# Inverse norms of the second token tile sent through DRAM rows, and the last output unit evacuated in two column halves

A Trainium2 kernel in Tile, reviewed for correctness before it was run.

## The reference

~~~python
import jax, jax.numpy as jnp
from jax import lax
import numpy as np
D_MODEL = 1024
BATCH = 1
SEQ = 2048
DEPTH = 1
CONV_WIDTH = D_MODEL
CONV_K = 3
N_Q_HEADS = 16
N_KV_HEADS = 4
HEAD_DIM = 64
ATTN_WIDTH = N_Q_HEADS * HEAD_DIM
KV_WIDTH = N_KV_HEADS * HEAD_DIM
WINDOW = 128
BLOCK = 128
N_BRANCHES = 2
EPS = 1e-6
NEG_INF = -1e30
IN_SIZES = (CONV_WIDTH, CONV_WIDTH, CONV_WIDTH, CONV_WIDTH,
            ATTN_WIDTH, KV_WIDTH, KV_WIDTH, ATTN_WIDTH,
            N_BRANCHES * D_MODEL)
IN_COLS = sum(IN_SIZES)
SPLIT_POINTS = tuple(int(c) for c in np.cumsum(IN_SIZES)[:-1])
kernel_name = "hybrid_shortconv_swa_sink_gated_block"
def rms_norm(x, g):
    xf = x.astype(jnp.float32)
    y = xf * lax.rsqrt(jnp.mean(xf * xf, axis=-1, keepdims=True) + EPS)
    return (y * g.astype(jnp.float32)).astype(x.dtype)
def causal_depthwise_conv(u, w):
    s = u.shape[1]
    up = jnp.pad(u, ((0, 0), (CONV_K - 1, 0), (0, 0)))
    y = up[:, 0:s] * w[0]
    for k in range(1, CONV_K):
        y = y + up[:, k:k + s] * w[k]
    return y
def sliding_window_attention(q, k, v, sinks):
    b, s = q.shape[0], q.shape[1]
    nb = s // BLOCK
    g = N_Q_HEADS // N_KV_HEADS
    qb = q.reshape(b, nb, BLOCK, N_KV_HEADS, g, HEAD_DIM)
    def band(t):
        tb = t.reshape(b, nb, BLOCK, N_KV_HEADS, HEAD_DIM)
        prev = jnp.pad(tb[:, :-1], ((0, 0), (1, 0), (0, 0), (0, 0), (0, 0)))
        return jnp.concatenate([prev, tb], axis=2)
    kb, vb = band(k), band(v)
    scale = HEAD_DIM ** -0.5
    scores = jnp.einsum('bnqhgd,bnkhd->bnhgqk', qb.astype(jnp.float32),
                        kb.astype(jnp.float32)) * scale
    blk = jnp.arange(nb)[:, None, None]
    q_pos = blk * BLOCK + jnp.arange(BLOCK)[None, :, None]
    k_pos = (blk - 1) * BLOCK + jnp.arange(2 * BLOCK)[None, None, :]
    diff = q_pos - k_pos
    valid = (diff >= 0) & (diff < WINDOW) & (k_pos >= 0)
    scores = jnp.where(valid[None, :, None, None], scores, NEG_INF)
    sink = sinks.astype(jnp.float32).reshape(N_KV_HEADS, g)[None, None, :, :, None, None]
    m = jnp.maximum(jnp.max(scores, axis=-1, keepdims=True), sink)
    p = jnp.exp(scores - m)
    p = p / (jnp.sum(p, axis=-1, keepdims=True) + jnp.exp(sink - m))
    out = jnp.einsum('bnhgqk,bnkhd->bnqhgd', p.astype(v.dtype), vb)
    return out.reshape(b, s, ATTN_WIDTH)
def hybrid_layer(x, norm_g, w_in, conv_w, q_norm_g, k_norm_g, sinks,
                 w_conv_out, w_attn_out, gate_b, w_out):
    b, s, _ = x.shape
    h = rms_norm(x, norm_g)
    u = jnp.einsum('bsd,dc->bsc', h, w_in)
    v_c, b_c, c_c, z_c, q, k, v, z_a, gate_logits = jnp.split(u, SPLIT_POINTS, axis=-1)
    y_c = b_c * causal_depthwise_conv(c_c * v_c, conv_w)
    y_c = y_c * jax.nn.silu(z_c)
    y_a = jnp.einsum('bsc,cd->bsd', y_c, w_conv_out)
    q = rms_norm(q.reshape(b, s, N_Q_HEADS, HEAD_DIM), q_norm_g)
    k = rms_norm(k.reshape(b, s, N_KV_HEADS, HEAD_DIM), k_norm_g)
    v = v.reshape(b, s, N_KV_HEADS, HEAD_DIM)
    o = sliding_window_attention(q, k, v, sinks) * jax.nn.silu(z_a)
    y_b = jnp.einsum('bsc,cd->bsd', o, w_attn_out)
    gates = jax.nn.sigmoid(gate_logits + gate_b)
    g_a, g_b = jnp.split(gates, N_BRANCHES, axis=-1)
    merged = g_a * y_a + g_b * y_b
    return x + jnp.einsum('bsd,de->bse', merged, w_out)
def setup_inputs(seed: int = 0) -> dict:
    key = jax.random.key(seed)
    ks = jax.random.split(key, 12)
    f32 = jnp.float32
    x = jax.random.normal(ks[0], (BATCH, SEQ, D_MODEL), f32)
    norm_g = 1.0 + 0.05 * jax.random.normal(ks[1], (DEPTH, D_MODEL), f32)
    w_in = jax.random.normal(ks[2], (DEPTH, D_MODEL, IN_COLS), f32) * D_MODEL ** -0.5
    conv_w = jax.random.normal(ks[3], (DEPTH, CONV_K, CONV_WIDTH), f32) * CONV_K ** -0.5
    q_norm_g = 1.0 + 0.05 * jax.random.normal(ks[4], (DEPTH, HEAD_DIM), f32)
    k_norm_g = 1.0 + 0.05 * jax.random.normal(ks[5], (DEPTH, HEAD_DIM), f32)
    sinks = 0.5 * jax.random.normal(ks[6], (DEPTH, N_Q_HEADS), f32)
    w_conv_out = jax.random.normal(ks[7], (DEPTH, CONV_WIDTH, D_MODEL), f32) * CONV_WIDTH ** -0.5
    w_attn_out = jax.random.normal(ks[8], (DEPTH, ATTN_WIDTH, D_MODEL), f32) * ATTN_WIDTH ** -0.5
    gate_b = 0.02 * jax.random.normal(ks[9], (DEPTH, N_BRANCHES * D_MODEL), f32)
    w_out = jax.random.normal(ks[10], (DEPTH, D_MODEL, D_MODEL), f32) * D_MODEL ** -0.5
    return {"x": x, "norm_g": norm_g, "w_in": w_in, "conv_w": conv_w,
            "q_norm_g": q_norm_g, "k_norm_g": k_norm_g, "sinks": sinks,
            "w_conv_out": w_conv_out, "w_attn_out": w_attn_out,
            "gate_b": gate_b, "w_out": w_out}
def reference(x, norm_g, w_in, conv_w, q_norm_g, k_norm_g, sinks,
              w_conv_out, w_attn_out, gate_b, w_out):
    for l in range(DEPTH):
        x = hybrid_layer(x, norm_g[l], w_in[l], conv_w[l], q_norm_g[l], k_norm_g[l],
                         sinks[l], w_conv_out[l], w_attn_out[l], gate_b[l], w_out[l])
    return x
_drawn_inputs = setup_inputs
def setup_inputs(seed=0):
    import zlib
    import numpy as np
    out = dict(_drawn_inputs(seed))
    spreads = {}
    factors = {'q_norm_g': 8.0, 'k_norm_g': 8.0, 'sinks': 200.0, 'gate_b': 8.0}
    for name, (base, spread) in spreads.items():
        noise = np.random.default_rng([zlib.crc32(name.encode()), seed]).standard_normal(out[name].shape)
        drawn = base * np.exp(spread * noise) if base else spread * noise
        out[name] = __import__('jax').numpy.asarray(drawn.astype(out[name].dtype))
    for name, factor in factors.items():
        out[name] = (out[name] * factor).astype(out[name].dtype)
    return out
~~~

## The kernel before

This version passed the check below.

Parts that the change does not touch are left out, as marked.

~~~python
from contextlib import ExitStack
import concourse.bass as bass
import concourse.tile as tile
from concourse import mybir
from concourse.masks import make_identity
from concourse._compat import with_exitstack
F32 = mybir.dt.float32
F32R = mybir.dt.float32r
I32 = mybir.dt.int32
AF = mybir.ActivationFunctionType
ALU = mybir.AluOpType
AX = mybir.AxisListType
P = 128
D = 1024
KC = D // P
T = 1024
H = 512
HB = H // P
NB = T // P
NH = 16
NKV = 4
G = NH // NKV
HD = 64
UC = 256
KP = KC // 2
EPS = 1e-6
NEG = -1e30
RSQRT_MAGIC = 0x5F3759DF
WARM = 10
Q_TWO = 0
WOVEN = 4
KV_BIG, W_FROM = 2, 8
W_LOADS = 0
KV_ORDER = 0
N_TAP, N_B = 3 * KC, 2 * KC
C_B, C_Q, C_K = N_TAP, N_TAP + N_B, N_TAP + N_B + 1
C_G = C_K + 1
C_S = C_G + KC
NC = C_S + NKV * 4
NC_WIDE = 96
COL_V, COL_B, COL_C, COL_Z = 0, 1024, 2048, 3072
COL_Q, COL_K, COL_VV, COL_ZA = 4096, 5120, 5376, 5632
COL_GA, COL_GB = 6656, 7680
COLS = {"q": COL_Q, "k": COL_K, "v": COL_VV, "b": COL_B, "ga": COL_GA, "gb": COL_GB, "z": COL_Z, "za": COL_ZA}
LH, UH = slice(0, HD), slice(HD, P)
QUADS = [slice(32 * k, 32 * k + 32) for k in range(4)]
TURN_WAIT = 3
V_, F_, B_, X_, L_, O_, S_ = 4, 2, 4, 9, 10, 13, 15
HALVES = (LH, UH)
FORMS = (1, 8, 5, 6, 2, 7, 3, 4)
Q_PARTS = [1, 3, 1, 4]
Q_SUMS = [8, 7, 5, 3]
ROOT = (1, 1, 1, 0)
BY_PE = [0, 0, 0, 0]
OP_X = [1, 1, 1, 7, 7, 7, 8, 11]
OP_P = [3, 2, 3, 4, 4, 4, 5, 4]
OP_L = [7, 8, 7, 7, 8, 7, 9, 7]
OP_R = [11, 13, 13, 14, 12, 14, 11, 14]
OP_F = [10, 13, 9, 12, 12, 18, 17, 16, 16, 16, 18, 15, 21, 22, 24, 24, 13, 15, 9, 15, 25, 23, 20, 25, 14, 18, 19, 18, 29, 29, 29, 29]
OP_S = [12, 14, 13, 13, 17, 17, 19, 20, 13, 19, 18, 20, 27, 21, 23, 28]
MINUS = (1, 3, 6, 7)
OP_K = [12, 12, 18, 22, 11, 13, 19, 36, 15, 31, 26, 29, 43, 40]
SEQ0 = (
    "q0 q1 q2 q3 cv0 cv1 cv2 cv3 b0 cv4 cv5 b1 b2 cv6 cv7 b3 ga0 gb2 gb1 ga2 gb0 ga1 gb3 ga3 z0 "
    "z1 z2 z3 za0 za1 za2+za3 ya0+ya1 ya2+ya3 yb0+yb1 yb2+yb3")
SEQ1 = (
    "ga0+ga1 k q0 v q1 q2 cv0 q3 cv1 cv2 b0 cv3 ga3 b1 cv4 cv5 cv6 b2 cv7 gb1 b3 gb3 ga2 gb0 "
    "gb2 z0 z1 z2 z3 za0 za1 za2+za3 ya0+ya1 ya2+ya3 yb0+yb1 yb2+yb3")
STATS_AT = 115
STATS_STEP = 5
ORDER = (1, 5, 6, 2, 7, 3, 4)
PAIR_PIECES = ((0, 0), (0, 1), (1, 0), (1, 1), (0, 2), (1, 2), (0, 3), (1, 3))
SUM_AT = {5: 0, 6: 1, 7: 2, 4: 3}
RAW_AT = {1: (0, 0), 2: (1, 0), 3: (1, 1)}
SET_AHEAD = 3
Z_AHEAD = 2
Y_AHEAD = 4
SET_STEP = 3
H_AT = (3, 15, 28, 80)
W_AT = [18, 30, 67, 84]
ADD_WAIT = 2
K_LOAD = 4
K_WAIT = 10
H_UP = 3
SUM_WAIT = 6
# ... lines 86 to 91 left out
EVAC = {(0, 0): 3, (1, 1): 4, (0, 1): 5, (1, 0): 6}
# ... lines 93 to 105 left out
):
    nc = tc.nc
    S = x.shape[1]
    NT = S // T
    x2, out2, xt2, w_in2 = x[0], out[0], xt, w_in
    w_co, w_ao, w_o = w_conv_out, w_attn_out, w_out[0]
    consts = ctx.enter_context(tc.tile_pool(name="consts", bufs=1))
    oppool = ctx.enter_context(tc.tile_pool(name="oppool", bufs=28))
    wpool = ctx.enter_context(tc.tile_pool(name="wpool", bufs=8))
    rawpool = ctx.enter_context(tc.tile_pool(name="rawpool", bufs=4))
    big = ctx.enter_context(tc.tile_pool(name="big", bufs=19))
    upool = ctx.enter_context(tc.tile_pool(name="upool", bufs=2))
    small = ctx.enter_context(tc.tile_pool(name="small", bufs=12))
    ps_x = ctx.enter_context(tc.tile_pool(name="ps_x", bufs=2, space=bass.MemoryType.PSUM))
    ps_y = ctx.enter_context(tc.tile_pool(name="ps_y", bufs=1, space=bass.MemoryType.PSUM))
    ps_s = ctx.enter_context(tc.tile_pool(name="ps_s", bufs=1, space=bass.MemoryType.PSUM))
    ps_m = ctx.enter_context(tc.tile_pool(name="ps_m", bufs=3, space=bass.MemoryType.PSUM))
    dram = ctx.enter_context(tc.tile_pool(name="dram", bufs=1, space=bass.MemoryType.DRAM))
    def slot(shape, dt, name):
        return big.tile(shape, dt, tag="big", name=name)
    def optile(name, shape=(P, 2, H), dt=F32R):
        return oppool.tile(list(shape), dt, tag="op", name=name)
    def x_bank(name):
        return ps_x.tile([P, H], F32, tag="x", name=name)
    def mbank(name):
        return ps_m.tile([P, HB, P], F32, tag="m", name=name)
    ET = mybir.EngineType
    ctx.enter_context(tc.manual_schedule(
        engines={ET.PE, ET.Activation, ET.DVE, ET.Pool, ET.SP}))
    q2d = [[dram.tile([P, 2 * NB, 2, 2, HD], F32, name=f"q2d{t}_{j}") for j in range(NKV)]
           for t in range(NT)]
    kd = [dram.tile([NKV, P, 2, T], F32, name=f"kd{t}") for t in range(NT)]
    vd = dram.tile([NKV, HD, S // HD + 2, P], F32, name="vd")
    rkd = [None] + [dram.tile([NKV, 2 * NB, HD], F32, name=f"rkd{t}") for t in range(1, NT)]
    od = [dram.tile([KC, P, T], F32, name=f"od{t}") for t in range(NT)]
    ocd = [dram.tile([KC, P, T], F32, name=f"ocd{t}") for t in range(NT)]
    ycd = [dram.tile([KC, P, T], F32, name=f"ycd{t}") for t in range(NT)]
    hd = [None] + [dram.tile([KC, P, T], F32, name=f"hd{t}") for t in range(1, NT)]
    sd = {}
    for key in [(k, t) for t in range(NT) for k in "hca"][1:] + [("w", 0)]:
        sd[key] = dram.tile([4, KP, P, H], F32, name="sd" + "_".join(str(i) for i in key))
    yd = [dram.tile([KC, P, T], F32, name=f"yd{t}") for t in range(NT)]
    md = [dram.tile([KC, P, T], F32, name=f"md{t}") for t in range(NT)]
    gd = [[dram.tile([KC, P, T], F32, name=f"gd{t}_{i}") for i in range(2)] for t in range(NT)]
    def hs(q):
        return slice(q * H, (q + 1) * H)
    wide = consts.tile([P, NC_WIDE], F32, name="cols")
    cols, ngain = wide[:, 0:NC], wide[:, NC_WIDE - KC :]
    nc.scalar.dma_start(cols, consts_in)
    zero = slot([P, H], F32R, "zero")
    zf = zero.bitcast(F32)
    nc.vector.memset(zf, 0.0)
    seen = small.tile([P, 1], F32, tag="sx", bufs=3, name="seen")
    nc.scalar.activation(out=seen, in_=zf[:, 0:1], func=AF.Sqrt)
    ident = consts.tile([P, P], F32, name="ident")
    make_identity(nc, ident)
    ones = slot([P, P], F32, "ones")
    nc.gpsimd.memset(ones, 1.0)
    mask_f = slot([P, 2, HD], F32, "mask_f")
    for h in range(2):
        nc.gpsimd.affine_select(
            out=mask_f[:, h, :], in_=ones[:, 0:HD], pattern=[[1, HD]], compare_op=ALU.is_gt,
            fill=0.0, base=h * HD, channel_multiplier=-1)
    mask_i = consts.tile([P, HD], I32, name="mask_i")
    for h in range(2):
        nc.gpsimd.tensor_copy(mask_i[HALVES[h]], mask_f[HALVES[h], h, :])
    negc = consts.tile([P, HD], F32, name="negc")
    nc.gpsimd.memset(negc, NEG)
    sink_r = cols[:, C_S:NC].rearrange("p (j h c) -> p j h c", h=2, c=2)
    nsink_r = consts.tile([P, NKV, 2, 2], F32, name="nsink_r")
    gqk = consts.tile([P, 1], F32, name="gqk")
    hbias = consts.tile([P, 2 * KC], F32, name="hbias")
    def zero_prev():
        for j in range(NKV):
            nc.gpsimd.dma_start(vd[j, :, 0:2].rearrange("k n d -> k (n d)"), zf[LH, 0 : 2 * P])
    def prep_cols():
        nc.vector.tensor_scalar(
            out=ngain, in0=cols[:, C_G : C_G + KC], scalar1=-1.0, scalar2=None, op0=ALU.mult)
        nc.vector.tensor_scalar(
            out=gqk, in0=cols[:, C_Q : C_Q + 1], scalar1=cols[:, C_K : C_K + 1],
            scalar2=HD ** -0.5, op0=ALU.mult, op1=ALU.mult)
        nc.vector.tensor_scalar(
            out=hbias, in0=cols[:, C_B:C_Q], scalar1=0.5, scalar2=None, op0=ALU.mult)
        nc.vector.tensor_scalar(
            out=nsink_r, in0=sink_r, scalar1=-1.0, scalar2=None, op0=ALU.mult)
    def tap(i, c):
        return cols[:, i * KC + c : i * KC + c + 1]
    halo = consts.tile([P, KC, 2], F32, name="halo")
    class Woven:
        def __init__(self):
            self.steps, self.inside = [], False
        def one(self):
            if self.steps and not self.inside:
                self.inside = True
                self.steps.pop(0)()
                self.inside = False
        def chain(self, *steps):
            left = list(steps)
# ... lines 204 to 213 left out
        def __getattr__(self, name):
            f = getattr(nc.vector, name)
            def g(*args, **kw):
                r = f(*args, **kw)
# ... lines 218 to 221 left out
    def rsqrt(a, n, name, src, scale, then, root=False):
        r = small.tile([P, n], F32, tag="sm", name=f"{name}_r")
        t = small.tile([P, n], F32, tag="sm", name=f"{name}_t")
        ts, stt = nc.vector.tensor_scalar, nc.vector.scalar_tensor_tensor
        first = lambda: ts(out=a, in0=src, scalar1=scale, scalar2=EPS, op0=ALU.mult, op1=ALU.add)
        if root:
            def rooted():
                first()
                nc.scalar.activation(out=t, in_=a, func=AF.Sqrt)
            steps = [rooted, lambda: nc.vector.reciprocal(out=r, in_=t)]
        else:
            steps = [
                first,
                lambda: ts(out=t.bitcast(I32), in0=a.bitcast(I32), scalar1=1, scalar2=None,
                           op0=ALU.logical_shift_right),
                lambda: ts(out=r.bitcast(I32), in0=t.bitcast(I32), scalar1=-1, scalar2=RSQRT_MAGIC,
                           op0=ALU.mult, op1=ALU.add)]
        for _ in range(1 if root else 3):
            steps += [
                lambda: nc.vector.tensor_tensor(out=t, in0=r, in1=r, op=ALU.mult),
                lambda: stt(out=t, in0=t, scalar=-0.5, in1=a, op0=ALU.mult, op1=ALU.mult),
                lambda: stt(out=r, in0=t, scalar=1.5, in1=r, op0=ALU.add, op1=ALU.mult)]
        return vec.chain(*steps, lambda: then(r))
    def split(hi, lo, src):
        nc.scalar.copy(hi, src)
        return vec.tensor_tensor(out=lo, in0=src, in1=hi.bitcast(F32), op=ALU.subtract)
    def add(o, a, b, eng=None):
        return (eng or vec).tensor_tensor(out=o, in0=a, in1=b, op=ALU.add)
    def sub(o, a, b, eng=None):
        return (eng or vec).tensor_tensor(out=o, in0=a, in1=b, op=ALU.subtract)
    def mul(o, a, b, eng=None):
        return (eng or vec).tensor_tensor(out=o, in0=a, in1=b, op=ALU.mult)
    plan, raws, ready, used, todo = [], {}, [], [0], []
    WRING, RAWS = 8, 4
    paired = set()
    live, rawlive = [0], [0]
    def load_half(i=None):
# ... lines 259 to 263 left out
        if kind == "R":
            raw = rawpool.tile([P, 2, H], F32, tag="raw", name=name)
# ... lines 266 to 269 left out
        else:
            raw = rawpool.tile([P, 2, KP, P], F32, tag="raw", name=name)
# ... lines 272 to 276 left out
            else:
                nc.sync.dma_start(raw, w[c0 // P].rearrange("r (p j c) -> r p j c", p=2, c=P))
        raws[i] = raw
        rawlive[0] += 1
# ... lines 281 to 284 left out
    def wpair(name):
        return [wpool.tile([P, KP * UC], F32R, tag="w", name=f"{name}{i}") for i in "hl"]
    def pieces_of(n):
# ... lines 288 to 290 left out
        def two(hi, lo, src):
            return (lambda: nc.scalar.copy(hi, src),
                    lambda: vec.tensor_tensor(
                        out=lo, in0=src, in1=hi.bitcast(F32), op=ALU.subtract))
        if kind == "R":
            return w, []
        if kind:
# ... lines 298 to 304 left out
            def single():
                if n in paired:
                    hl = [slot([P, KP, P], F32R, f"{name}_d{i}") for i in "hl"]
                else:
                    d = wpool.tile([P, 2, KP, P], F32R, tag="w", name=f"{name}_d")
# ... lines 310 to 312 left out
            def sums():
                ra, rb = raws[2 * n], raws[2 * n + 1]
                def f():
                    sub(ra[:, 0], ra[:, 0], rb[:, 0])
                    summed.append(vec.chain(
                        lambda: add(rb[:, 0], rb[:, 0], rb[:, 1]),
                        lambda: sub(rb[:, 1], rb[:, 1], ra[:, 0]),
                        lambda: sub(ra[:, 1], ra[:, 1], rb[:, 1])))
                return (lambda: None, f)
            summed = []
            def of_sums(*args):
# ... lines 324 to 335 left out
    def open_prep():
        n = len(ready)
        if n >= len(plan):
            return False
        got = []
        for i in (n, n + 1) if n in paired else (n,):
# ... lines 342 to 349 left out
    def piece():
        if not todo and (len(ready) > used[0] or not open_prep()):
            return None
        n, i, cost, last, f = todo[0]
        need = [2 * n + i] if plan[n][0] == "P" else [2 * n, 2 * n + 1][: 1 + min(i, 1)]
        if live[0] + cost > WRING or any(k not in raws for k in need):
            return None
        todo.pop(0)
        live[0] += cost
        rawlive[0] -= last
        return f()
    def force(n, m):
        while m not in ready[n]:
            ab = piece()
            assert ab is not None, (plan[n], m, live)
            for f in ab:
                f()
    def unit(key):
        n = used[0]
        assert plan[n][2] == key, (plan[n][2], key)
        while len(ready) <= n:
            open_prep()
        used[0] += 1
        return n
    Y0 = ps_y.tile([P, H], F32, tag="y", name="Y")
    USES = (({1, 2}, 2), ({5, 6}, 2), ({7, 3}, 2), ({4}, 1))
    done = {}
    B_AT = {(0, 0): 1, (1, 0): 2, (0, 1): 8, (1, 1): 3}
    def product(ps, u, n, ops, start):
        force(u, n)
        hi, lo = ready[u][n]
        for j in range(KP):
            b = ops[n][j]
            for i, (w, m) in enumerate(((hi, 0), (hi, 1), (lo, 0))):
                nc.tensor.matmul(
                    ps, lhsT=w[:, j, :], rhs=b[:, m, :],
                    start=start and j == 0 and i == 0, stop=j == KP - 1 and i == 2,
                    skip_group_check=not start)
        d = done.setdefault(u, set())
        d.add(n)
        live[0] -= sum(c for m, c in USES if n in m and m <= d and not (u in paired and n == 4))
    def spare(name):
        return consts.tile([P, H], F32, tag="s5", bufs=2, name=name)
    def flat_bank(name):
        return mbank(name).rearrange("p b q -> p (b q)")
    def sunit(key, ops, fin, two=False, other=False):
        u = unit(key)
        nm = "_".join(str(i) for i in key)
        bank = flat_bank if other else x_bank
        xb = bank(f"X{nm}")
        product(xb, u, 1, ops, True)
        Y = flat_bank(f"Y{nm}") if other else Y0
        nc.scalar.copy(Y, xb)
        yield
        if two:
            product(xb, u, 2, ops, False)
            fin(0, 0, xb)
            yield
        vb = bank(f"V{nm}")
        product(vb, u, 5, ops, True)
        s5 = spare(f"s5{nm}")
        nc.scalar.copy(s5, vb)
        yield
        product(Y, u, 6, ops, False)
        add(vb, s5, Y)
        yield
        if not two:
            product(xb, u, 2, ops, False)
            fin(0, 0, xb)
            yield
        product(Y, u, 7, ops, False)
        fin(1, 1, (Y, s5))
        yield
        product(vb, u, 3, ops, False)
        fin(0, 1, vb)
        yield
        product(Y, u, 4, ops, False)
        fin(1, 0, Y)
        yield
    def qunit(key, ops, fin):
        u = unit(key)
        nm = "_".join(str(i) for i in key)
        for q in range(2):
            for i in range(2):
                ps = x_bank(f"Q{nm}_{i}_{q}")
                for p in range(2):
                    force(u, (i, p))
                    hi, lo = ready[u][i, p]
                    for j in range(KP):
                        b = ops[B_AT[p, q]][j]
                        for k, (w, m) in enumerate(((hi, 0), (hi, 1), (lo, 0))):
                            nc.tensor.matmul(
                                ps, lhsT=w[:, j, :], rhs=b[:, m, :],
                                start=p == 0 and j == 0 and k == 0, stop=p == 1 and j == KP - 1 and k == 2)
                    if p:
                        fin(i, q, ps)
                        live[0] -= 2 * q
                    yield
    def kv_by_token(places, banks):
        for blocks, chunks, last in places:
            for c in chunks:
# ... lines 451 to 455 left out
                for b, k in pairs:
                    if b not in banks:
                        banks[b] = bank_of(b)
                    q, i = divmod(b, HB)
                    x = plain_ops[B_AT[c % 2, q]][c // 2]
                    m, w = terms[k]
                    nc.tensor.matmul(
                        banks[b], lhsT=x[:, m, i * P : (i + 1) * P], rhs=w[c % 2],
                        start=c == 0 and k == 0, stop=c == KC - 1 and k == 2)
                if last and c % 2 and c // 2 < KP - KV_BIG:
                    live[0] -= 2
            yield
    def into(dst, val, vector=False):
        if isinstance(val, tuple):
            add(dst, *val)
        elif vector:
            vec.tensor_copy(dst, val)
        else:
            nc.scalar.copy(dst, val)
    def plain(val, name):
        if isinstance(val, tuple):
            t = slot([P, H], F32, name)
            add(t, *val)
            return t
        return val
    def x_load(t, b, eng):
# ... lines 482 to 484 left out
        return xt
    def x_square(xt, ss, i, junk=None):
        nc.scalar.activation(out=xt if junk is None else junk, in_=xt, func=AF.Square, accum_out=ss[:, i : i + 1])
    def x_rsqrt(t, b0, n, ss, dst, root=False):
        ms = small.tile([P, n], F32, tag="sm", name=f"ms{t}_{b0}")
        return rsqrt(ms, n, f"hr{t}_{b0}", ss, 1.0 / D, lambda r: nc.vector.tensor_copy(dst, r), root)
    def x_roots(t, q, rs, pt=None):
        if pt is None:
            pt = mbank(f"ptr{t}_{q}")
        for b in range(HB):
            nc.tensor.transpose(pt[:, b, :], rs[:, b : b + 1].to_broadcast([P, P]), ident)
        rb = slot([P, H], F32, f"rb{t}_{q}")
        nc.scalar.copy(rb, pt.rearrange("p b q -> p (b q)"))
        return rb
    def gain(c):
        return cols[:, C_G + c : C_G + c + 1]
    def x_norm(h, c, rb, minus=False):
        vec.scalar_tensor_tensor(
            out=h, in0=h, scalar=ngain[:, c : c + 1] if minus else gain(c), in1=rb,
            op0=ALU.mult, op1=ALU.mult)
    def new_op(nm, m, j, ops):
        o = optile(f"op{nm}_{m}_{j}")
        ops.setdefault(m, {})[j] = o
        return o
    def op_split(t, m, j, src, ops):
        o = new_op(f"h{t}", m, j, ops)
        if m not in MINUS:
            split(o[:, 0], o[:, 1], src)
            return
        nc.scalar.activation(out=o[:, 0], in_=src, func=AF.Copy, scale=-1.0)
        vec.scalar_tensor_tensor(
            out=o[:, 1], in0=src, scalar=-1.0, in1=o[:, 0].bitcast(F32),
            op0=ALU.mult, op1=ALU.subtract)
    def raw_load(t, q, c, st):
        h = st["raw"][c, q] = slot([P, H], F32, f"h{t}_{q}_{c}")
        nc.gpsimd.dma_start(h, xt2[c * P : (c + 1) * P, t * T + q * H : t * T + (q + 1) * H])
    def norm_l(t, c, st):
        x_norm(st["raw"][c, 0], c, st["rb"][0], c % 2 == 0)
    def norm_r(t, c, st):
        x_norm(st["raw"][c, 1], c, st["rb"][1], c % 2 == 1)
    def gather(o, a):
        nc.gpsimd.dma_start(o, a, accum_op=ALU.add)
    def first_sum(j, st):
        raw = st["raw"]
# ... lines 529 to 575 left out
    rtok = consts.tile([P, NB], F32, name="rtok")
    class KV:
        def __init__(self):
            self.banks, self.ss, self.nats = {}, {}, {}
        def squares(self, n):
            q, i = divmod(n, 2)
            if i == 0:
                self.ss[q] = small.tile([P, 4 * HB], F32, tag="ss", bufs=3, name=f"kss0_{q}")
# ... lines 584 to 608 left out
        def rms(self, q):
            ms = small.tile([P, 4 * HB], F32, tag="sm", name=f"k0_{q}_ms")
# ... lines 611 to 635 left out
    def head_square(pt, name):
        sq = pt.rearrange("p b q -> p (b q)")
        nc.scalar.activation(out=sq, in_=sq, func=AF.Square)
        return sq
    def head_reduce(sq, ss, n):
        vec.tensor_reduce(
            out=ss[:, n * 8 : (n + 1) * 8], in_=sq.rearrange("p (h d) -> p h d", d=HD), axis=AX.X, op=ALU.add)
    def head_rms(ss, name, then, root=False):
        ms = small.tile([P, 32], F32, tag="sm", name=f"{name}_ms")
        rsqrt(ms, 32, name, ss, 1.0 / HD, then, root)
    rqs = {}
    def squares_sum(a, name):
        got = small.tile([P, 32], F32, tag="sm", name=f"{name}_g")
        both = small.tile([P, 32], F32, tag="sm", name=f"{name}_b")
# ... lines 650 to 656 left out
    def fin_q(t, j):
        by_pe = t == 0 and BY_PE[j]
        ss = small.tile([P, 32 if by_pe else 64], F32, tag="ss" if by_pe else "ss4", bufs=3 if by_pe else 2, name=f"qss{t}_{j}")
# ... lines 660 to 711 left out
        def by_query(r):
            rq = consts.tile([P, 2, HB, 2, 2], F32, tag="rq", bufs=4, name=f"rq{t}_{j}")
# ... lines 714 to 723 left out
    def fin_k(t):
        ss = small.tile([P, 64], F32, tag="ss4", bufs=2, name=f"kss{t}")
# ... lines 726 to 748 left out
        def kept(r):
            rt = small.tile([P, 32], F32, tag="sm", name=f"k{t}_rt")
# ... lines 751 to 788 left out
    lows = [consts.tile([P, 2, 2 * P], F32R, name=f"lows{i}") for i in range(2)]
# ... lines 790 to 824 left out
    def att_scores(t, j, b, ld):
# ... lines 826 to 829 left out
        sp = ps_s.tile([P, 2, 2, 2 * P], F32, tag="s", name=f"s{nm}")
# ... lines 831 to 846 left out
        st = small.tile([P, 6, G], F32, tag="st", name=f"st{nm}")
# ... lines 848 to 869 left out
    def att_flip(t, j, b, p):
# ... lines 871 to 873 left out
        fd = dram.tile([P, G * P], F32, name=f"fd{nm}")
# ... lines 875 to 927 left out
    def fin_cv(t, k, ys):
        u = upool.tile([P, 2 * H + 2], F32, tag="u", name=f"u{t}_{k}")
# ... lines 930 to 968 left out
    def fin_g(t, w, j):
# ... lines 970 to 981 left out
        return fin
    def sums_of(key, j, r, eng, n0=None):
        def first():
            sub(r[0, 0], r[0, 1], r[0, 0])
# ... lines 986 to 988 left out
        def second():
# ... lines 990 to 992 left out
            eng.dma_start(sd[key][3, j], r[1, 0])
        if n0 is not None:
            put(n0, first)
            put(n0 + 1, second)
        return second, first
    def raw_of(key):
# ... lines 999 to 1002 left out
    def load_set(key, n0, ops):
        nm = "_".join(str(i) for i in key)
        raw = raw_of(key)
        for idx, m in enumerate(ORDER):
            for jj in range(2):
                js = slice(2 * jj, 2 * jj + 2)
                if m in SUM_AT:
                    src = sd[key][SUM_AT[m], js]
                else:
                    p, q = RAW_AT[m]
                    src = raw[p, js, :, hs(q)]
                got = []
                def ld(m=m, jj=jj, src=src, got=got):
                    if jj == 0:
                        pair = upool.tile([P, 2 * H + 2], F32, tag="u", name=f"in{nm}_{m}_{jj}")
                        got.extend(pair[:, hs(i)] for i in range(2))
                        nc.sync.dma_start(
                            pair[:, 0 : 2 * H].rearrange("p (j x) -> p j x", j=2),
                            src.rearrange("j p x -> p j x"))
                    else:
                        for i in range(2):
                            got.append(slot([P, H], F32, f"in{nm}_{m}_{jj}_{i}"))
                            nc.sync.dma_start(got[i], src[i])
                def put_in(i, m=m, jj=jj, got=got):
                    o = new_op(nm, m, 2 * jj + i, ops)
                    split(o[:, 0], o[:, 1], got[i])
                n = n0 + SET_STEP * idx + 2 + jj
                put(n - SET_AHEAD, ld)
                for i in range(2):
                    put(n, lambda i=i, f=put_in: f(i))
    def fin_z(t, j, src, nm, key, to, at_of, eng):
# ... lines 1034 to 1036 left out
        def load(i, q):
            o = got[i, q] = slot([P, H], F32, f"{nm}in{t}_{j}_{i}_{q}")
            nc.sync.dma_start(o, src(2 * j + i, q))
        for (i, q), e in EVAC.items():
            put(at_of(e) - Z_AHEAD, lambda i=i, q=q: load(i, q))
        def fin(i, q, val):
# ... lines 1043 to 1047 left out
            def last():
                o = got[i, q]
                mul(o, o, s)
                if (i, q) != (0, 1):
                    later(lambda: eng.dma_start(to[k, :, hs(q)], o))
                left[0] -= 1
                if left[0] < 2:
                    steps[left[0]]()
            if isinstance(val, tuple):
                add(s, *val)
                put(tick[0] + 1, lambda: gate(s))
            else:
                gate(val)
        return fin
    def fin_y(t, w, j, at_of):
        th = {}
        nm = "ya" if w == 0 else "yb"
        def get(i, q):
            k = 2 * j + i
            th[i, q] = slot([P, H], F32, f"th{nm}{t}_{k}_{q}")
            nc.sync.dma_start(th[i, q], gd[t][w][k, :, hs(q)])
        for (i, q), e in EVAC.items():
            put(at_of(e) - Y_AHEAD, lambda i=i, q=q: get(i, q))
        def fin(i, q, val):
            k = 2 * j + i
            m = th[i, q]
            val = plain(val, f"{nm}p{t}_{k}_{q}")
            vec.scalar_tensor_tensor(
                out=m, in0=m, scalar=1.0, in1=val, op0=ALU.add, op1=ALU.mult)
            if w:
                nc.gpsimd.dma_start(md[t][k, :, hs(q)], m, accum_op=ALU.add)
            else:
                later(lambda: nc.sync.dma_start(md[t][k, :, hs(q)], m))
        return fin
    def fin_o(n):
        xrs = {}
        def rows_of(i):
            return slice((2 * n + i) * P, (2 * n + i + 1) * P)
        def get(i, q):
            xr = xrs[i, q] = slot([P, H], F32, f"xr{n}_{i}_{q}")
            nc.sync.dma_start(xr, x2[rows_of(i), hs(q)])
        def fin(i, q, val):
            o = plain(val, f"o{n}_{i}_{q}")
            xr = xrs[i, q]
            vec.scalar_tensor_tensor(
                out=xr, in0=o, scalar=0.5, in1=xr, op0=ALU.mult, op1=ALU.add)
            nc.sync.dma_start(out2[rows_of(i), hs(q)], xr)
        return fin, get
    def w_prep(n0):
        for j in range(KP):
            r = {}
            def ld(j=j, r=r):
                for p in range(2):
                    for q in range(2):
                        r[p, q] = slot([P, H], F32, f"wo_{j}_{p}_{q}")
                        c = 2 * j + p
                        nc.gpsimd.dma_start(r[p, q], w_o[c * P : (c + 1) * P, hs(q)])
            put(n0 + W_AT[j], ld)
            sums_of(("w", 0), j, r, nc.gpsimd, n0 + W_AT[j] + 4)
    def h_stats(t, n0):
        st = x_state(t)
        xs, rt, seen_ = st["x"], {}, {}
        def ld(b):
            xs[b] = upool.tile([P, 2 * H + 2], F32, tag="u", name=f"x{t}_{b}")[:, 0:D]
            r0 = t * T + b * P
            nc.gpsimd.dma_start(xs[b], x2[r0 : r0 + P, :])
        def square(b):
            if b % 2 == 0:
                st["ss"][b] = small.tile([P, 2], F32, tag="sx", bufs=3, name=f"ss{t}_{b}")
            x_square(xs[b], st["ss"][b - b % 2], b % 2)
        def norm(b0):
            q, i = divmod(b0, HB)
            if i == 0:
                rt[q] = small.tile([P, HB], F32, tag="sr", bufs=2, name=f"rt{t}_{q}")
            seen_[b0] = x_rsqrt(t, b0, 2, st["ss"][b0], rt[q][:, i : i + 2])
        for b in range(NB):
            n = n0 + STATS_STEP * b
            put(n, lambda b=b: ld(b))
            put(n + 4, lambda b=b: square(b))
            if b % 2:
                put(n + 5, lambda b=b: norm(b - 1))
                put(n + 7, lambda b=b: seen_[b - 1]())
        st["rt"] = rt
    def h_prep(t, n0):
        st = x_state(t)
        rb = {}
        def roots(q):
            if q == 0:
                rb["banks"] = ps_s.tile([P, 2, HB, P], F32, tag="s", name=f"ptr{t}")
            rb[q] = x_roots(t, q, st["rt"][q], rb["banks"][:, q])
        for q in range(2):
            put(n0 + H_AT[0] + q, lambda q=q: roots(q))
        for j in range(KP):
            r = {}
            def ld(q, j=j, r=r):
                if j < H_UP and q == 0:
                    for p in range(2):
                        two = upool.tile([P, 2 * H + 2], F32, tag="u", name=f"h{t}_{2 * j + p}")
                        for k in range(2):
                            r[p, k] = two[:, hs(k)]
                for p in range(2):
                    if j >= H_UP:
                        r[p, q] = slot([P, H], F32, f"h{t}_{q}_{2 * j + p}")
                    c = 2 * j + p
                    nc.gpsimd.dma_start(
                        r[p, q], xt2[c * P : (c + 1) * P, t * T + q * H : t * T + (q + 1) * H])
            def norm(q, j=j, r=r):
                for p in range(2):
                    x_norm(r[p, q], 2 * j + p, rb[q])
                    if (p, q) != (0, 1):
                        nc.gpsimd.dma_start(hd[t][2 * j + p, :, hs(q)], r[p, q])
            n = n0 + 1 + H_AT[j]
            for q in range(2):
                put(n + q, lambda q=q, f=ld: f(q))
                put(n + q + 3, lambda q=q, f=norm: f(q))
            sums_of(("h", t), j, r, nc.gpsimd, n + 7)
    def both(a, b):
        for _ in a:
            yield
            next(b)
            yield
    NJ = KC // 2
    for t in range(NT):
        def s(key, *srcs):
            plan.append(("S", srcs, key))
        def at_(key, c0):
            s(key, (w_in2, c0), (w_in2, c0 + P))
        if t == 0:
            for i in range(2):
                plan.append(("R", wkv[i * H : (i + 1) * H], ("kv", i)))
        for word in (SEQ0, SEQ1)[t].split():
            both_ = word.split("+")
            for name in both_:
                if len(both_) > 1:
                    paired.add(len(plan))
                key, j = name.rstrip("0123456789"), int(name[-1]) if name[-1].isdigit() else None
                if key in ("ya", "yb"):
                    w = w_co if key == "ya" else w_ao
                    s((key, t, j), (w, j * UC), (w, j * UC + P))
                elif key == "cv":
                    s((key, t, j), (w_in2, COL_C + j * P), (w_in2, COL_V + j * P))
                elif j is None:
                    at_((key, t), COLS[key])
                else:
                    at_((key, t, j), COLS[key] + j * UC)
                if t == 0 and name == "q0":
                    plan[-1] = ("P",) + plan[-1][1:]
    for n in range(S // P // 2):
        t, c0 = divmod(2 * n * P, T)
        if n < 2:
            paired.add(len(plan))
        s(("o", n), (md[t], c0), (md[t], c0 + P))
    state = {}
    def x_state(t):
        return state.setdefault(t, {"raw": {}, "ops": {}, "x": {}, "ss": {}})
    st = x_state(0)
    raw, ops, xs = st["raw"], st["ops"], st["x"]
    xts, plain_ops = {}, {}
    FIRST_X = {(0, 0): (1,), (0, 1): (2, 3), (1, 0): (4,), (1, 1): (5,), (2, 0): (6,), (2, 1): (7,)}
    def xt_load(c, q):
        if c not in xts:
            xts[c] = optile(f"xt{c}", (P, T), F32)
        h = raw[c, q] = xts[c][:, hs(q)]
        nc.sync.dma_start(h, xt2[c * P : (c + 1) * P, hs(q)])
    xt_load(0, 0)
    for n in range(4):
# ... lines 1214 to 1216 left out
    def plain_op(c, q):
# ... lines 1218 to 1220 left out
        vec.scalar_tensor_tensor(
            out=o[:, 1], in0=h, scalar=gain(c), in1=o[:, 0].bitcast(F32),
            op0=ALU.mult, op1=ALU.subtract)
    for n in range(2):
        open_prep()
    for n in range(KC // 2):
        u, h = divmod(n, 2)
        if n < KP - KV_BIG:
            live[0] += 2
# ... lines 1230 to 1247 left out
    def rows(q):
        for b in range(q * HB, (q + 1) * HB):
            xs[b] = x_load(0, b, nc.sync)
    first_w(3)
    rows(0)
# ... lines 1253 to 1257 left out
    def stats(q, i0):
        if i0 == 0:
            st["ss"][q] = small.tile([P, HB], F32, tag="sx", bufs=3, name=f"ss0_{q}")
        for i in range(i0, i0 + 2):
            x_square(xs[q * HB + i], st["ss"][q], i)
    rooted = {}
    def roots(q):
        rooted[q] = x_rsqrt(0, q * HB, HB, st["ss"][q], rtok[:, q * HB : (q + 1) * HB], True)
    def turned(q):
        rooted[q]()
        if q == 0:
            rooted["banks"] = ps_s.tile([P, 2, HB, P], F32, tag="s", name="ptr0")
        st.setdefault("rb", {})[q] = x_roots(
            0, q, rtok[:, q * HB : (q + 1) * HB], rooted["banks"][:, q])
    put(1, prep_cols)
    for n, f in zip(OP_X, (
# ... lines 1274 to 1303 left out
    KV_AT = {"p": OP_K[:4], "v": OP_K[4:8], "r": OP_K[8:10], "b": OP_K[10:]}
# ... lines 1305 to 1311 left out
    def bank_of(b):
# ... lines 1313 to 1318 left out
        if b % 2 == 0:
            halves[b] = ps_s.tile([P, 2, H], F32, tag="s", name=f"kv{b}")
# ... lines 1321 to 1428 left out
def kernel(**inputs):
# ... lines 1430 to 1435 left out
    for name, a in _layout(_np, **{k: _np.asarray(v) for k, v in inputs.items()}).items():
        a = _np.ascontiguousarray(a)
        arrays[f"in_{name}"] = a
        args.append(nc.dram_tensor(f"in_{name}", a.shape, mybir.dt.from_np(a.dtype), kind="ExternalInput").ap())
    args.append(nc.dram_tensor("out_0", arrays["in_x"].shape, F32, kind="ExternalOutput").ap())
# ... lines 1441 to 1445 left out
~~~

## The change

The change takes the second tile's row-norm broadcast off the tensor engine. All eight blocks' inverse roots collect in one 32-column tile, a vector-engine 32x32 block transpose turns them into rows, and a small DRAM buffer `rd` is read back broadcast over 128 partitions, so `ps_s` and a PSUM evacuation are no longer needed there. The second part shortens the kernel's tail. For the last output unit the final Strassen product is split into two 256-column halves in two PSUM banks, so the first half is combined and stored while the second is still being multiplied.

~~~diff
--- before.py
+++ after.py
@@ -135,8 +135,9 @@
     q2d = [[dram.tile([P, 2 * NB, 2, 2, HD], F32, name=f"q2d{t}_{j}") for j in range(NKV)]
            for t in range(NT)]
     kd = [dram.tile([NKV, P, 2, T], F32, name=f"kd{t}") for t in range(NT)]
     vd = dram.tile([NKV, HD, S // HD + 2, P], F32, name="vd")
+    rd = [None] + [dram.tile([NB, 4, 32], F32, name=f"rd{t}") for t in range(1, NT)]
     rkd = [None] + [dram.tile([NKV, 2 * NB, HD], F32, name=f"rkd{t}") for t in range(1, NT)]
     od = [dram.tile([KC, P, T], F32, name=f"od{t}") for t in range(NT)]
     ocd = [dram.tile([KC, P, T], F32, name=f"ocd{t}") for t in range(NT)]
     ycd = [dram.tile([KC, P, T], F32, name=f"ycd{t}") for t in range(NT)]
@@ -374,18 +375,20 @@
     Y0 = ps_y.tile([P, H], F32, tag="y", name="Y")
     USES = (({1, 2}, 2), ({5, 6}, 2), ({7, 3}, 2), ({4}, 1))
     done = {}
     B_AT = {(0, 0): 1, (1, 0): 2, (0, 1): 8, (1, 1): 3}
-    def product(ps, u, n, ops, start):
+    def product(ps, u, n, ops, start, cs=slice(0, H)):
         force(u, n)
         hi, lo = ready[u][n]
         for j in range(KP):
             b = ops[n][j]
             for i, (w, m) in enumerate(((hi, 0), (hi, 1), (lo, 0))):
                 nc.tensor.matmul(
-                    ps, lhsT=w[:, j, :], rhs=b[:, m, :],
+                    ps[:, cs], lhsT=w[:, j, :], rhs=b[:, m, cs],
                     start=start and j == 0 and i == 0, stop=j == KP - 1 and i == 2,
                     skip_group_check=not start)
+        if cs.stop < H:
+            return
         d = done.setdefault(u, set())
         d.add(n)
         live[0] -= sum(c for m, c in USES if n in m and m <= d and not (u in paired and n == 4))
     def spare(name):
@@ -418,14 +421,22 @@
             fin(0, 0, xb)
             yield
         product(Y, u, 7, ops, False)
         fin(1, 1, (Y, s5))
+        if key == LAST:
+            Z = flat_bank("Z")
+            nc.scalar.copy(Z[:, UC:], Y[:, UC:])
         yield
         product(vb, u, 3, ops, False)
         fin(0, 1, vb)
         yield
-        product(Y, u, 4, ops, False)
-        fin(1, 0, Y)
+        if key == LAST:
+            for ps, cs in ((Y, slice(0, UC)), (Z, slice(UC, H))):
+                product(ps, u, 4, ops, False, cs)
+                fin(1, 0, ps, cs)
+        else:
+            product(Y, u, 4, ops, False)
+            fin(1, 0, Y)
         yield
     def qunit(key, ops, fin):
         u = unit(key)
         nm = "_".join(str(i) for i in key)
@@ -1085,14 +1096,14 @@
             return slice((2 * n + i) * P, (2 * n + i + 1) * P)
         def get(i, q):
             xr = xrs[i, q] = slot([P, H], F32, f"xr{n}_{i}_{q}")
             nc.sync.dma_start(xr, x2[rows_of(i), hs(q)])
-        def fin(i, q, val):
+        def fin(i, q, val, cs=slice(0, H)):
             o = plain(val, f"o{n}_{i}_{q}")
             xr = xrs[i, q]
             vec.scalar_tensor_tensor(
-                out=xr, in0=o, scalar=0.5, in1=xr, op0=ALU.mult, op1=ALU.add)
-            nc.sync.dma_start(out2[rows_of(i), hs(q)], xr)
+                out=xr[:, cs], in0=o[:, cs], scalar=0.5, in1=xr[:, cs], op0=ALU.mult, op1=ALU.add)
+            nc.sync.dma_start(out2[rows_of(i), hs(q)][:, cs], xr[:, cs])
         return fin, get
     def w_prep(n0):
         for j in range(KP):
             r = {}
@@ -1105,9 +1116,11 @@
             put(n0 + W_AT[j], ld)
             sums_of(("w", 0), j, r, nc.gpsimd, n0 + W_AT[j] + 4)
     def h_stats(t, n0):
         st = x_state(t)
-        xs, rt, seen_ = st["x"], {}, {}
+        xs, seen_ = st["x"], {}
+        rt = small.tile([P, 32], F32, tag="sr", bufs=2, name=f"rt{t}")
+        put(n0, lambda: nc.gpsimd.memset(rt, 0.0))
         def ld(b):
             xs[b] = upool.tile([P, 2 * H + 2], F32, tag="u", name=f"x{t}_{b}")[:, 0:D]
             r0 = t * T + b * P
             nc.gpsimd.dma_start(xs[b], x2[r0 : r0 + P, :])
@@ -1115,27 +1128,29 @@
             if b % 2 == 0:
                 st["ss"][b] = small.tile([P, 2], F32, tag="sx", bufs=3, name=f"ss{t}_{b}")
             x_square(xs[b], st["ss"][b - b % 2], b % 2)
         def norm(b0):
-            q, i = divmod(b0, HB)
-            if i == 0:
-                rt[q] = small.tile([P, HB], F32, tag="sr", bufs=2, name=f"rt{t}_{q}")
-            seen_[b0] = x_rsqrt(t, b0, 2, st["ss"][b0], rt[q][:, i : i + 2])
+            seen_[b0] = x_rsqrt(t, b0, 2, st["ss"][b0], rt[:, b0 : b0 + 2])
+        def kept():
+            rows_ = small.tile([P, 32], F32, tag="sr", bufs=2, name=f"rr{t}")
+            nc.vector.transpose(out=rows_, in_=rt)
+            for a in range(4):
+                nc.gpsimd.dma_start(rd[t][:, a], rows_[32 * a : 32 * a + NB])
         for b in range(NB):
             n = n0 + STATS_STEP * b
             put(n, lambda b=b: ld(b))
             put(n + 4, lambda b=b: square(b))
             if b % 2:
                 put(n + 5, lambda b=b: norm(b - 1))
                 put(n + 7, lambda b=b: seen_[b - 1]())
-        st["rt"] = rt
+        put(n0 + STATS_STEP * (NB - 1) + 8, kept)
     def h_prep(t, n0):
         st = x_state(t)
         rb = {}
         def roots(q):
-            if q == 0:
-                rb["banks"] = ps_s.tile([P, 2, HB, P], F32, tag="s", name=f"ptr{t}")
-            rb[q] = x_roots(t, q, st["rt"][q], rb["banks"][:, q])
+            rb[q] = slot([P, H], F32, f"rb{t}_{q}")
+            row = rd[t][q * HB : (q + 1) * HB].rearrange("b a x -> (b a x)")
+            nc.gpsimd.dma_start(rb[q], row.unsqueeze(0).to_broadcast([P, H]))
         for q in range(2):
             put(n0 + H_AT[0] + q, lambda q=q: roots(q))
         for j in range(KP):
             r = {}
@@ -1166,8 +1181,9 @@
             yield
             next(b)
             yield
     NJ = KC // 2
+    LAST = ("o", S // P // 2 - 1)
     for t in range(NT):
         def s(key, *srcs):
             plan.append(("S", srcs, key))
         def at_(key, c0):
~~~

## The check

The check is the build for the chip, then a run in the instruction-level simulator with its race detector on. The run must end, and the outputs must be finite and agree with the reference within bounds. The ways it can end:

A. it passes
B. a data race: two accesses to the same memory (SBUF, PSUM or DRAM) that nothing orders, a PSUM bank conflict among them
C. a semaphore race: a wait that different increments can meet, or an increment or clear that is not ordered with a wait and can change what the wait sees
D. deadlock or hang: instructions wait on each other for ever, whether the build finds the cycle, the simulator stops, or the run times out
E. NaN or inf turns up in an output or on the way
F. wrong values: finite, but they differ from the reference by more than the check allows
G. a read of memory that was never written or still holds another tile's data, or an access out of bounds
H. the build refuses the kernel: no space, an operand or instruction that the hardware rules do not allow, or a check of the builder such as low-precision accumulation
I. the chip stops the program with an error

## The review, before the run

**Written-bits of bank `Z` (riskiest).** `nc.scalar.copy(Z[:, UC:], Y[:, UC:])` seeds PSUM from ScalarE. `product(ps, u, 4, ops, False, cs)` then adds with no start flag. The Trainium skill's PSUM page says a ScalarE write does not set the bits, so the sum is right only if an earlier matmul left columns 256..511 set.
- `Z` takes one of three `m` slots. The visible late users are the `other=True` units (X, Y and V); `o0` and `o1` are marked as a pair, so `o1` is probably the last of them.
- X and V start with a full 512-column `start=True` product, and Y receives full-width products 6, 7 and 4. All three banks therefore end with every bit set.
- Four 128-column transposes into one bank could leave bits clear. Attention must finish before `yb`, so any such use precedes these units.
- The old `Y{nm}` in `flat_bank` already relied on the same seeding and passed.

**Order around Y and Z.** Product 7 is followed by `fin(1, 1, (Y, s5))` on DVE, the ACT copy to Z, product 3, and then product 4 into `Y[:, :UC]`. The ACT read and PE write touch different columns of one bank, and DVE and ACT both read Y. Tile tracks dependencies per bank, so these pairs are serialised. Z's first half is never written, but `fin` reads only `o[:, cs]`.

**Slots for Z.** If the unit used `m` banks itself, Z would be the fourth tile on three slots. X's last read, `fin(0, 0, xb)`, comes earlier, so no cycle forms.

**Bookkeeping.** The first half returns at `if cs.stop < H`. The second reaches `done` and `live` once. The second `force` finds form 4 ready. `LAST` is bound before any generator runs. Only `fin_o` receives `cs`, and `("o", 7)` is the matching key. The two output DMAs cover columns 0..255 and 256..511 of the same half row, each once.

**Index path of `rd`.** The block transpose gives `rows_[32a+b, x] = rt[32a+x, b]`. The DMA puts that at `rd[b, a, x]`, which is token 128b+32a+x. Flattening `b a x` over four blocks gives 512 values in token order, which is what `x_norm` expects in `rb[q]`. Columns 8..31 of `rt` come from the Pool memset, so the transpose reads no NaN. Both the memset followed by the DVE copies and the four `rd` writes followed by the broadcast read are tracked through tiles.

**Timing of `kept`.** The last root is flushed at n0+42 and `kept` runs at n0+43, which is tick 158 if `STATS_AT` is the start. `roots(0)` now needs all eight blocks, where it needed four before. The call to `h_prep` is not shown.
- The old `roots(1)`, at start+4, already needed the flush at 157, so the start was at least 153.
- The two `upool` tiles taken at start+4 also need the last x square, at 154, to be past.
- Only a start of 153 or 154 would read `rd` before it is written. A start at a later unit boundary is far likelier.

**Space.** Tag `sr` grows from two 16-byte tiles to two 128-byte tiles, about 200 bytes per partition. The visible pools are already large: `oppool` 112 KiB, `big` 38 KiB, `wpool` 32 KiB. The margin is unknown but the growth is small. PSUM stays at 2+1+2+3 = 8 banks.

**Pool queue.** The broadcast waits for `rd` and for a `big` slot. It takes that slot at the same program point as the old evacuation, and every wait points backwards.

**Numerics.** The transpose and DMAs copy fp32 values unchanged. The column split leaves each element's accumulation order alone.

The place that deserves the least trust is the seeded accumulation in `Z`, followed by the unseen start tick of `h_prep`.

A 85%, B 2%, C 1%, D 2%, E 1%, F 3%, G 3%, H 3%, I 0%

Forecast: A.

## The result

The version passed the check. It also gave the right result on a Trainium2 chip.

## Why

**The seeded sum in `Z`.** `nc.scalar.copy(Z[:, UC:], Y[:, UC:])` is a ScalarE write, and `product(ps, u, 4, ops, False, cs)` then adds to it without a start flag. The Trainium skill's PSUM page says ScalarE writes neither set nor clear the written-bits, so the add works only where an earlier matmul left them set.

In `sunit`, the `X` and `V` banks open with full-width `start=True` products, and `Y` gets full-width products. A bank last used by an `other=True` unit therefore has the bits of columns 256 to 511 set. Had the bits been clear, the twelve matmuls would have dropped the seed and left only product 4, a finite wrong value. The simulator follows these bits and the outputs agreed, so they were set. Which tile last held the bank of `Z` is in lines left out.

**The value that is seeded.** The copy stands after `product(Y, u, 7, ops, False)` and before the two calls of `product(ps, u, 4, ops, False, cs)`. The right columns of `Y` hold everything except form 4 at that point. Tile orders PE write, ACT read and the later PE write on the bank of `Y`. Copying before product 7 would have lost that product in half the columns (not run).

**Two halves.** PE writes `Y[:, 0:256]` and then `Z[:, 256:512]`, so the DVE read of the first half and the PE write of the second are in different banks. `fin(1, 0, ps, cs)` reads only `o[:, cs]`, so the unwritten left half of `Z` is never touched. Dropping `cs` from all three operands would read it (not run). The early `return` under `if cs.stop < H` lets `done` and `live` count form 4 once. The two stores cover disjoint columns of the same rows.

**The row path.** The block transpose gives `rows_[32a+b, x] = rt[32a+x, b]`. The store of `rows_[32 * a : 32 * a + NB]` into `rd[t][:, a]` places that value at `rd[b, a, x]`, token 128b+32a+x. `rearrange("b a x -> (b a x)")` over four blocks is 512 tokens in order. Storing the rows in another order of `a` without changing the flattening would have permuted the norms and stayed finite (not run).

**Columns 8 to 31 of `rt`.** The transpose reads all 32 columns, and only eight receive roots. `put(n0, lambda: nc.gpsimd.memset(rt, 0.0))` fills the rest before the first roots, which are started at `n0 + 10` and flushed by `n0 + 12`. Without the memset the transpose would read memory that was never written.

**Store before broadcast.** The skill's DMA page says two DMAs on one queue are not ordered where one reads what the other wrote. Here `rd` is a tile from the `dram` pool, so Tile tracks the four stores and makes the broadcast wait. That needs the stores to come first in code order. `kept` runs at `n0 + 43` of `h_stats`. The call of `h_prep` is left out, but a read placed first would have met unwritten DRAM, and the run ended clean.

**Space.** The two `sr` tiles grow from 16 to 128 bytes per partition, and the build accepted it. PSUM remains 2+1+2+3 = 8 banks.

**Not settled.** The pass does not show how far `h_prep` starts after `kept`, nor the SBUF margin. No run with a part left out is shown.

## On a chip

The Trainium skill's PSUM page says that the written-bits that a core inherits from earlier kernels persist across executes. It matters to `Z` only if no matmul of this kernel sets those columns first, and the `X` and `V` products of `sunit` suggest that one does. This version also gave the right result on a Trainium2 chip, which shows it for that run's starting state.

## The review in hindsight

The forecast was right. The step that decided it was the account of the written-bits: "X and V start with a full 512-column `start=True` product, and Y receives full-width products 6, 7 and 4." It asked for the state of the bank on which a ScalarE seed depends and looked for it in the earlier users of the same slots, where reading only the new lines would not have shown it. The index work on `rd[b, a, x]` was the second closing step, since a mistake there would be finite and silent.

Two links stayed inferences: "`o1` is probably the last of them", and the start tick of `h_prep`, where the review narrowed the bad starts to 153 or 154 and called them unlikely. Both rest on lines left out, and the review said so by naming them as the least trusted places. There is no real flaw in the steps that carry the answer.

## What to carry to other kernels

When an accumulation is moved to a new PSUM bank by a ScalarE or VectorE copy, find the last matmuls that used that bank and check that they left the written-bits set on all the columns, in all the quadrants, to be added to. When a product is split by columns, check that every reader takes the same slice and that the bookkeeping still counts the product once. When a small tile goes through a block transpose and DRAM, write out the index of one element from end to end, fill the columns that the transpose reads but nobody writes, and, under Tile, place the store before the load in code order; without Tile, make the load wait on the store's semaphore.
